# A change to a kernel

A Trainium2 kernel in Tile for eight cores. Each change is traced through the code before it is run; then its result is given, and at the end why.

## The inputs

From the reference program:

~~~python
D_MODEL = 1024
BATCH = 1
SEQ = 512
DEPTH = 1
CHUNK = 64
N_HEADS = 8
HEAD_DIM = 64
D_ATTN = N_HEADS * HEAD_DIM
LEFT_CHUNKS = 8
BAND = (LEFT_CHUNKS + 1) * CHUNK
REL_CLIP = 128
N_REL = 2 * REL_CLIP + 1
D_CONV = D_MODEL // 2
CONV_W = 31
N_BRANCH = 2
D_IN = 2 * D_CONV + 3 * D_ATTN + N_BRANCH * D_MODEL
PEER_HEADS = 8
PEER_NKEYS = 128
PEER_N = PEER_NKEYS * PEER_NKEYS
PEER_DQ = 256
PEER_DH = PEER_DQ // 2
PEER_TOPK = 16
PEER_BLOCK = 128
EPS = 1e-6
NEG_INF = -1e30
kernel_name = 'hybrid_conv_chunkattn_peer_adaln'
_drawn_inputs = setup_float32
def setup_float32(seed: int = 0) -> dict:
    key = jax.random.key(0)
    ks = jax.random.split(key, 24)
    f32 = jnp.float32
    def nrm(k, shape, scale):
        return jax.random.normal(k, shape, f32) * scale
    L, D = DEPTH, D_MODEL
    return {
        'x': nrm(ks[0], (BATCH, SEQ, D), 1.0),
        'c': nrm(ks[1], (BATCH, D), 1.0),
        'w_ada': nrm(ks[2], (L, D, 6 * D), 0.5 * D ** -0.5),
        'b_ada': nrm(ks[3], (L, 6 * D), 0.02),
        'norm1_g': 1.0 + nrm(ks[4], (L, D), 0.1),
        'norm2_g': 1.0 + nrm(ks[5], (L, D), 0.1),
        'w_in': nrm(ks[6], (L, D, D_IN), D ** -0.5),
        'conv_dw': nrm(ks[7], (L, CONV_W, D_CONV), CONV_W ** -0.5),
        'conv_b': nrm(ks[8], (L, D_CONV), 0.02),
        'conv_ln_g': 1.0 + nrm(ks[9], (L, D_CONV), 0.1),
        'conv_ln_b': nrm(ks[10], (L, D_CONV), 0.02),
        'w_conv_out': nrm(ks[11], (L, D_CONV, D), D_CONV ** -0.5),
        'q_norm_g': 1.0 + nrm(ks[12], (L, HEAD_DIM), 0.1),
        'k_norm_g': 1.0 + nrm(ks[13], (L, HEAD_DIM), 0.1),
        'rel_bias': nrm(ks[14], (L, N_HEADS, N_REL), 0.5),
        'w_attn_out': nrm(ks[15], (L, D_ATTN, D), D_ATTN ** -0.5),
        'w_out': nrm(ks[16], (L, D, D), D ** -0.5),
        'peer_wq': nrm(ks[17], (L, D, PEER_HEADS * PEER_DQ), D ** -0.5),
        'peer_keys': nrm(ks[18], (L, PEER_HEADS, 2, PEER_NKEYS, PEER_DH), PEER_DH ** -0.5),
        'peer_u': nrm(ks[19], (L, PEER_N, D), D ** -0.5),
        'peer_v': nrm(ks[20], (L, PEER_N, D), PEER_HEADS ** -0.5),
    }
def setup_float32(seed=0):
    import zlib
    import numpy as np
    out = dict(_drawn_inputs(seed))
    spreads = {}
    factors = {'b_ada': 4.096,
     'norm1_g': 4.14,
     'norm2_g': 2.697,
     'conv_b': 8.0,
     'conv_ln_g': 4.216,
     'conv_ln_b': 23.077,
     'q_norm_g': 8.0,
     'k_norm_g': 8.0,
     'rel_bias': 4.995}
    for name, (base, spread) in spreads.items():
        noise = np.random.default_rng([zlib.crc32(name.encode()), seed]).standard_normal(out[name].shape)
        drawn = base * np.exp(spread * noise) if base else spread * noise
        out[name] = __import__('jax').numpy.asarray(drawn.astype(out[name].dtype))
    for name, factor in factors.items():
        out[name] = (out[name] * factor).astype(out[name].dtype)
    return out
def setup_inputs():
    return {k: jnp.asarray(v).astype(jnp.bfloat16) for k, v in setup_float32(0).items()}
~~~

## The kernel

This version passes the check below. Parts that the changes do not touch are left out, as marked.

~~~python
from concourse import mybir
import concourse.bass as bass
from concourse.masks import make_identity
BF = mybir.dt.bfloat16
F32 = mybir.dt.float32
U32 = mybir.dt.uint32
ALU = mybir.AluOpType
AF = mybir.ActivationFunctionType
AX = mybir.AxisListType
EN = mybir.EngineType
GROUPS = [list(range(8))]
EPS = 1e-6
NEG = -3.0e38
def input_shard_spec():
    eight = ("core_a", "core_b", "hbm")
    return {
        "peer_u": (None, eight, None),
        "peer_v": (None, eight, None),
    }
def kernel(tc, ins, outs):
    nc = tc.nc
    V, S, T, P, Q = nc.vector, nc.scalar, nc.tensor, nc.gpsimd, nc.sync
    def exchange(dst, src, **kw):
        red = "reduce" in kw
        with tc.collective(replica_groups=GROUPS, shared_outs=[dst], shared_ins=[src] if red else [], sems=1) as cc:
            (r,) = cc.sems
            inc = cc.remote_dma_broadcast_einops(dst, src, remote_sem=r, **kw)
            cc.wait_inc(r, inc, acquire=[dst], acquire_for_writing=[src] if red else [])
    def exchanges(*parts):
        with tc.collective(replica_groups=GROUPS, shared_outs=[p[0] for p in parts], sems=len(parts)) as cc:
            incs = []
            for (dst, src, kw), r in zip(parts, cc.sems):
                incs.append((r, cc.remote_dma_broadcast_einops(dst, src, remote_sem=r, **kw), dst))
            for r, inc, dst in incs:
                cc.wait_inc(r, inc, acquire=[dst])
    x, w_in = ins["x"], ins["w_in"]
    with tc.sbuf_pool(name="const", bufs=1) as cst, tc.sbuf_pool(name="big", bufs=1) as big, \
            tc.psum_pool(name="ps", bufs=8) as psp, tc.tile_pool(name="dr", bufs=1, space=bass.MemoryType.DRAM) as drp, \
            tc.manual_schedule(engines={EN.PE, EN.Activation, EN.DVE, EN.SP, EN.Pool}):
        def bank(dt=F32):
            return psp.tile([128, 512] if dt == F32 else [128, 1024], dt, tag="b", name="b")
        wa = big.tile([128, 16384], BF, tag="r1", name="xa")
# ... lines 43 to 47 left out
        ust = big.tile([128, 16, 1024], BF, tag="r2", name="ust")
        wy = big.tile([128, 16, 1024], BF, tag="wv", name="wy")
        wco, wao, wot = wy[:, 0:4, :], wy[:, 4:8, :], wy[:, 8:16, :]
        wqh = cst.tile([128, 8, 256], BF, name="wqh")
        keyT = cst.tile([128, 2, 128], BF, name="keyT")
        fr = tc.sbuf_pool(name="front", bufs=1)
        frp = fr.__enter__()
        ccol = frp.tile([128, 8], BF, name="ccol")
        S.dma_start(out=ccol[:], in_=ins["c"][0, :].rearrange("(p b) -> p b", b=8))
        epst = cst.tile([128, 1], F32, name="epst")
        V.memset(epst[:], EPS)
        dmy = cst.tile([128, 1], F32, name="dmy")
        S.activation(out=dmy[:], in_=epst[:], func=AF.Tanh)
        S.dma_start(out=xt[:, 2, :], in_=x[0, 256:384, :])
        brows = frp.tile([56, 128], BF, name="brows")
        brows2 = frp.tile([16, 128], BF, name="brows2")
        rows_of = lambda n: ins[n][0, :].rearrange("(b p) -> b p", p=128)
        S.dma_start(out=brows[0:48, :], in_=rows_of("b_ada"))
        S.dma_start(out=brows[48:56, :], in_=rows_of("norm1_g"))
        ident = cst.tile([128, 128], BF, name="ident")
        make_identity(nc, ident[:])
        rb = frp.tile([1, 257], BF, name="rb")
        ppid = nc.gpsimd.partition_id()
        P.dma_start(out=rb[:], in_=ins["rel_bias"][0, bass.ds(ppid, 1), :])
        flip = cst.tile([128, 128], BF, name="flip")
        P.memset(flip[:], 0.0)
        P.affine_select(out=flip[:], in_=flip[:], compare_op=ALU.not_equal, fill=1.0, base=-127,
                        pattern=[[1, 128]], channel_multiplier=1)
        cw = frp.tile([16, 2, 64], BF, name="cw")
        P.memset(cw[:], 0.0)
        def load_x(t):
            Q.dma_start(out=xt[:, t, :], in_=x[0, 128 * t:128 * t + 128, :])
        def load_ada(h):
            w = 256 + 256 * h
            Q.dma_start(out=wad[h], in_=ins["w_ada"][0, :, bass.ds(pid * w + 2048 * h, w)].rearrange("(p b) n -> p b n", b=8))
# ... lines 83 to 87 left out
        Q.dma_start(out=cw[0:15, :, :], in_=ins["conv_dw"][0, 0:30, bass.ds(pid * 64, 64)].rearrange("(a b) c -> a b c", b=2))
        Q.dma_start(out=cw[15:16, 0, :], in_=ins["conv_dw"][0, 30:31, bass.ds(pid * 64, 64)])
        def wcol(dst, base, n):
            Q.dma_start(out=dst, in_=w_in[0, :, bass.ds(pid * n + base, n)].rearrange("(b p) n -> p b n", p=128))
        for j in range(2):
            wcol(wqkv[:, :, 64 * j:64 * j + 64], 1024 + 512 * j, 64)
        qkg = frp.tile([128, 2, 64], BF, name="qkg")
        for j, n in enumerate(("q_norm_g", "k_norm_g")):
            P.dma_start(out=qkg[:, j, :], in_=ins[n][0:1, :].to_broadcast([128, 64]))
        P.dma_start(out=brows2[0:8, :], in_=rows_of("norm2_g"))
        P.dma_start(out=brows2[8:12, :], in_=rows_of("conv_ln_g"))
        P.dma_start(out=brows2[12:16, :], in_=rows_of("conv_ln_b"))
        cbrow = frp.tile([1, 64], BF, name="cbrow")
        xoT = frp.tile([128, 8, 4, 16], F32, name="xoT")
        kst = frp.tile([128, 2, 128], BF, name="kst")
        def loads_a():
            for j in range(2):
                wcol(wab[:, :, 64 * j:64 * j + 64], 512 * j, 64)
            for j in range(2):
                wcol(wgt[:, :, 128 * j:128 * j + 128], 2560 + 1024 * j, 128)
            load_ada(1)
            Q.dma_start(out=fdr[:], in_=frow[:])
            Q.dma_start(out=cbrow[:], in_=ins["conv_b"][0:1, bass.ds(pid * 64, 64)])
            load_u(0)
            fap = fdr[:]
            Q.dma_start(out=mb[:], in_=bass.AP(fap.tensor, fap.offset, [[1, 128], [1, 512]]))
            Q.dma_start(out=wao, in_=ins["w_attn_out"][0].rearrange("(b p) n -> p b n", p=128))
        def load_wot(j, n):
            Q.dma_start(out=wot[:, j:j + n, :], in_=ins["w_out"][0, 128 * j:128 * (j + n), :].rearrange("(b p) n -> p b n", p=128))
        def load_u(i, n=4):
            Q.dma_start(out=ust[:, i:i + n, :],
                        in_=ins["peer_u"][0, 128 * i:128 * (i + n), :].rearrange("(i j) d -> j i d", j=128))
        def loads_b():
            load_wot(7, 1)
            load_u(4, 1)
            load_u(5, 1)
            load_u(6, 2)
            Q.dma_start(out=kst[:], in_=ins["peer_keys"][0, bass.ds(pid, 1)].rearrange("h z k d -> k (h z) d"))
            load_u(8, 1)
            load_u(9, 1)
            load_u(10, 2)
            load_u(12, 1)
            Q.dma_start(out=wqh[:], in_=ins["peer_wq"][0, :, bass.ds(pid * 256, 256)].rearrange("(b p) n -> p b n", p=128))
        identf = cst.tile([128, 128], F32, name="identf")
        V.tensor_copy(out=identf[:], in_=ident[:])
        onesf = cst.tile([128, 128], F32, name="onesf")
        V.memset(onesf[:], 1.0)
        onesb = cst.tile([128, 128], BF, name="onesb")
        V.memset(onesb[:], 1.0)
        meanb = cst.tile([128, 128], BF, name="meanb")
        V.memset(meanb[:], 1.0 / 1024)
        mhalf = cst.tile([128, 1], F32, name="mhalf")
        V.memset(mhalf[:], -0.5)
        cf = frp.tile([128, 3, 8], F32, name="cf")
        chl = frp.tile([128, 8, 2], BF, name="chl")
        S.activation(out=cf[:, 0, :], in_=ccol[:], func=AF.Tanh, scale=0.5)
        S.activation(out=dmy[:], in_=epst[:], func=AF.Sqrt)
        V.scalar_tensor_tensor(out=cf[:, 1, :], in0=cf[:, 0, :], scalar=1.0, in1=ccol[:], op0=ALU.add, op1=ALU.mult)
        V.tensor_scalar(out=cf[:, 2, :], in0=cf[:, 1, :], scalar1=0.5, scalar2=None, op0=ALU.mult)
        V.tensor_copy(out=chl[:, :, 0], in_=cf[:, 2, :])
        V.tensor_tensor(out=chl[:, :, 1], in0=cf[:, 2, :], in1=chl[:, :, 0], op=ALU.subtract)
        fdr = drp.tile([1, 640], BF, name="fdr")
        mb = frp.tile([128, 512], BF, name="mb")
        frow = frp.tile([1, 640], BF, name="frow")
        rc = frp.tile([128, 2], BF, name="rc")
        f1 = tc.sbuf_pool(name="f1", bufs=1)
        f1p = f1.__enter__()
        ss = frp.tile([128, 4], F32, name="ss")
        rs = frp.tile([128, 2, 4], F32, name="rs")
        rh = frp.tile([128, 4], BF, name="rh")
        junk = f1p.tile([128, 1024], BF, tag="rsb", name="junk")
        dg = f1p.tile([128, 8, 128], BF, tag="dg", name="dg")
        xT = ust[:, 8:12, :].rearrange("p i d -> p (i d)").rearrange("p (b l) -> p b l", b=8)
        def turn_x(t, copy):
            pt = bank(BF)
            for b in range(8):
                T.transpose(pt[:, 128 * b:128 * b + 128], xt[:, t, 128 * b:128 * b + 128], ident[:])
            copy(out=xT[:, :, 128 * t:128 * t + 128], in_=pt[:].rearrange("p (b l) -> p b l", b=8))
        def square(t):
            S.activation(out=junk[:], in_=xt[:, t, :], func=AF.Square, accum_out=ss[:, t:t + 1])
        def modcols(h, summed=True):
            n = 2 + 2 * h
            pm = bank()
            for k in range(n):
                for b in range(8):
                    T.matmul(pm[:, 2 * k:2 * k + 2], lhsT=wad[h][:, b, 128 * k:128 * k + 128], rhs=chl[:, b, :], start=b == 0, stop=b == 7)
            if not summed:
                return pm
            mc = frp.tile([128, n], F32, name="mc%d" % h)
            V.tensor_reduce(out=mc[:], in_=pm[:, 0:2 * n].rearrange("p (k z) -> p k z", z=2), axis=AX.X, op=ALU.add)
            return mc
        pdm = bank()
        def warm(n, w=512):
            for k in range(n):
                T.matmul(pdm[:, 0:w], lhsT=ident[:], rhs=xt[:, 0, 0:w], start=True, stop=True)
        square(0)
        square(2)
        V.scalar_tensor_tensor(out=wa[:, 2048:3072], in0=xt[:, 1, :], scalar=1.0, in1=xt[:, 1, :], op0=ALU.mult, op1=ALU.mult, accum_out=ss[:, 1:2])
# ... lines 186 to 191 left out
        modx = cst.tile([128, 8, 2], F32, name="modx")
        exchange(modx[:], mc[:], repeat="R p f -> S p R f")
        V.tensor_copy(out=wqkv[0:1, 0, 128:129], in_=mc[0:1, 0:1])
        wcol(wqkv[:, :, 128:192], 2048, 64)
        turn_x(2, V.tensor_copy)
        square(3)
        S.activation(out=rs[:, 0, :], in_=ss[:], func=AF.Sqrt, scale=1.0 / 1024, bias=epst[:])
        pt = bank(BF)
        T.transpose(pt[:, 0:56], brows[:], ident[0:56, 0:56])
        bc = cst.tile([128, 72], F32, name="bc")
        V.tensor_copy(out=bc[:, 0:56], in_=pt[:, 0:56])
        turn_x(3, S.copy)
        mod = cst.tile([128, 48], F32, name="mod")
        a1 = cst.tile([128, 8], F32, name="a1")
        V.tensor_tensor(out=mod[:, 0:16], in0=modx[:].rearrange("p r f -> p (r f)"), in1=bc[:, 0:16], op=ALU.add)
        V.scalar_tensor_tensor(out=a1[:], in0=mod[:, 8:16], scalar=1.0, in1=bc[:, 48:56], op0=ALU.add, op1=ALU.mult)
        for k in range(2):
            T.transpose(pt[:, 100 + 2 * k:101 + 2 * k], rb[:, 128 - 128 * k:256 - 128 * k], ident[0:1, 0:1])
        V.tensor_copy(out=rc[:], in_=pt[:, 100:104].rearrange("p (a b) -> p a b", b=2)[:, :, 0])
        T.transpose(pt[:, 64:80], brows2[:], ident[0:16, 0:16])
        pt0 = pt
        T.transpose(pt[:, 80:96], cw[:].rearrange("a b c -> a (b c)"), ident[0:16, 0:16])
        warm(3)
        psm = bank()
        for k in range(2):
            T.matmul(psm[0:1, 128 * k:128 * k + 128], lhsT=rc[:, k:k + 1], rhs=flip[:], start=True, stop=True)
        id2 = frp.tile([128, 64], BF, name="id2")
        P.tensor_tensor(out=id2[:], in0=ident[:, 0:64], in1=ident[:, 64:128], op=ALU.add)
        dtap = frp.tile([128, 16, 64], BF, name="dtap")
        V.reciprocal(out=rs[:, 0, :], in_=rs[:, 0, :])
        V.tensor_copy(out=rh[:], in_=rs[:, 0, :])
        V.tensor_tensor(out=rs[:, 1, :], in0=rs[:, 0, :], in1=rh[:], op=ALU.subtract)
        P.tensor_tensor(out=dg[:], in0=ident[:].unsqueeze(1).to_broadcast([128, 8, 128]),
                        in1=rs[:].rearrange("p z t -> p (z t)").unsqueeze(2).to_broadcast([128, 8, 128]), op=ALU.mult)
        P.tensor_copy(out=xoT[:], in_=xT.rearrange("p b (t s k) -> p b t s k", t=4, s=8)[:, :, :, bass.ds(ppid, 1), :].rearrange("p b t s k -> p b t (s k)"))
        qk = frp.tile([128, 4, 128], F32, name="qk")
        vv = frp.tile([128, 4, 64], BF, name="vv")
        bis = frp.tile([128, 192], F32, name="bis")
        hh = f1p.tile([128, 8, 512], BF, name="hh")
        with tc.sbuf_pool(name="hp", bufs=1) as hp:
            whi = hp.tile([128, 8, 192], BF, name="whi")
            wlo = hp.tile([128, 8, 128], BF, name="wlo")
            shl = hp.tile([128, 2, 8], BF, name="shl")
            rbs = hp.tile([128, 512], F32, name="rbs")
            prb, pbi = bank(), bank()
            pq = [bank() for _ in range(4)]
            def wide(b):
                xs = hp.tile([128, 512], F32, name="xs", bufs=3)
                if b in (5, 7):
                    P.tensor_tensor(out=xs[:], in0=xT[:, b, :], in1=rbs[:], op=ALU.mult)
                else:
                    V.tensor_tensor(out=xs[:], in0=xT[:, b, :], in1=prb[:], op=ALU.mult)
                if b == 7:
                    P.tensor_scalar(out=hh[:, b, :], in0=xs[:], scalar1=a1[:, b:b + 1], scalar2=mod[:, b:b + 1], op0=ALU.mult, op1=ALU.add)
                else:
                    S.activation(out=hh[:, b, :], in_=xs[:], func=AF.Identity, scale=a1[:, b:b + 1], bias=mod[:, b:b + 1])
            for b in range(8):
                S.activation(out=whi[:, b, :], in_=wqkv[:, b, :], func=AF.Copy, scale=a1[:, b:b + 1])
            for b in range(8):
                V.scalar_tensor_tensor(out=wlo[:, b, :], in0=wqkv[:, b, 0:128], scalar=a1[:, b:b + 1], in1=whi[:, b, 0:128], op0=ALU.mult, op1=ALU.subtract)
                if b == 0:
                    wtap = hp.tile([128, 16], F32, name="wtap")
                    V.tensor_scalar(out=wtap[:], in0=pt[:, 80:96], scalar1=0.5, scalar2=None, op0=ALU.mult)
                    P.tensor_tensor(out=dtap[:], in0=id2[:].unsqueeze(1).to_broadcast([128, 16, 64]),
                                    in1=wtap[:].unsqueeze(2).to_broadcast([128, 16, 64]), op=ALU.mult)
                if b == 1:
                    V.tensor_copy(out=shl[:, 0, :], in_=mod[:, 0:8])
                    V.tensor_tensor(out=shl[:, 1, :], in0=mod[:, 0:8], in1=shl[:, 0, :], op=ALU.subtract)
                for t in range(4):
                    T.matmul(pq[t][:, 0:192], lhsT=xT[:, b, 128 * t:128 * t + 128], rhs=whi[:, b, :], start=b == 0, stop=False)
                    T.matmul(pq[t][:, 0:128], lhsT=xT[:, b, 128 * t:128 * t + 128], rhs=wlo[:, b, :], start=False, stop=b == 7)
                if b == 1:
                    for t in range(4):
# ... lines 265 to 282 left out
        ssq = frp.tile([128, 8], F32, name="ssq")
        sq = f1p.tile([128, 8, 64], F32, tag="rsb", name="sq")
# ... lines 285 to 287 left out
        iom = cst.tile([128, 128, 16], BF, name="iom")
        a2 = cst.tile([128, 8], F32, name="a2")
        ga1 = cst.tile([128, 8], F32, name="ga1")
        f2 = tc.sbuf_pool(name="f2", bufs=1, reuse_waits="tile")
        f2p = f2.__enter__()
        gq = f2p.tile([128, 64], F32, name="gq")
        P.tensor_tensor(out=gq[:], in0=qkg[:, 0, :], in1=qkg[:, 1, :], op=ALU.mult)
        P.tensor_scalar(out=gq[:], in0=gq[:], scalar1=0.125, scalar2=None, op0=ALU.mult)
        pm2 = modcols(1, False)
        pab = bank()
        for b in range(8):
            T.matmul(pab[:], lhsT=wab[:, b, :], rhs=hh[:, b, :], start=b == 0, stop=b == 7)
        qk8 = qk[:].rearrange("p t (a d) -> p (t a) d", a=2)
        V.tensor_tensor(out=sq[:, 4:8, :], in0=qk8[:, 4:8, :], in1=qk8[:, 4:8, :], op=ALU.mult)
        V.tensor_reduce(out=ssq[:, 4:8], in_=sq[:, 4:8, :], axis=AX.X, op=ALU.add)
        rq = f2p.tile([128, 4, 2], F32, name="rq")
        S.activation(out=rq[:].rearrange("p t a -> p (t a)"), in_=ssq[:], func=AF.Sqrt, scale=1.0 / 64, bias=epst[:])
        mc2 = frp.tile([128, 4], F32, name="mc2")
        V.tensor_reduce(out=mc2[:], in_=pm2[:, 0:8].rearrange("p (k z) -> p k z", z=2), axis=AX.X, op=ALU.add)
        modx2 = cst.tile([128, 8, 4], F32, name="modx2")
        V.tensor_copy(out=bc[:, 56:72], in_=pt0[:, 64:80])
        for t in range(2):
            V.scalar_tensor_tensor(out=vv[:, t, :], in0=pq[t][:, 128:192], scalar=rs[:, 0, t:t + 1], in1=bis[:, 128:192], op0=ALU.mult, op1=ALU.add)
        V.reciprocal(out=rq[:], in_=rq[:])
        u2 = frp.tile([128, 544], BF, name="u2")
        P.memset(u2[:], 0.0)
        tb = f1p.tile([64, 512], F32, tag="dg", name="tb")
        S.activation(out=tb[:], in_=pab[64:128, :], func=AF.Tanh, scale=0.5)
        qn = f2p.tile([128, 2, 4, 64], F32, name="qn")
        hl5 = f2p.tile([128, 4, 5, 64], BF, name="hl5")
        qk4 = qk[:].rearrange("p t (a d) -> p t a d", a=2)
        P.tensor_tensor(out=qn[:, 0], in0=qk4[:, :, 0, :], in1=rq[:, :, 0:1].to_broadcast([128, 4, 64]), op=ALU.mult)
        P.tensor_copy(out=hl5[:, :, 0, :], in_=qn[:, 0])
        P.tensor_tensor(out=hl5[:, :, 1, :], in0=qn[:, 0], in1=hl5[:, :, 0, :], op=ALU.subtract)
        V.tensor_tensor(out=qn[:, 1], in0=qk4[:, :, 1, :], in1=gq[:].unsqueeze(1).to_broadcast([128, 4, 64]), op=ALU.mult)
        V.tensor_tensor(out=qn[:, 1], in0=qn[:, 1], in1=rq[:, :, 1:2].to_broadcast([128, 4, 64]), op=ALU.mult)
        V.tensor_copy(out=hl5[:, :, 2, :], in_=qn[:, 1])
        V.tensor_copy(out=hl5[:, :, 3, :], in_=hl5[:, :, 2, :])
        V.tensor_tensor(out=hl5[:, :, 4, :], in0=qn[:, 1], in1=hl5[:, :, 2, :], op=ALU.subtract)
        gr = frp.tile([128, 8, 2, 64], BF, name="gr")
        send = frp.tile([128, 2, 4, 64], BF, name="send")
        recv = frp.tile([64, 2, 8, 64], BF, name="recv")
        for t in range(2, 4):
            V.scalar_tensor_tensor(out=vv[:, t, :], in0=pq[t][:, 128:192], scalar=rs[:, 0, t:t + 1], in1=bis[:, 128:192], op0=ALU.mult, op1=ALU.add)
        gs = frp.tile([128, 2, 512], BF, name="gs")
        def gate(j, pg=None, b0=0, b1=8):
            pg = pg or bank()
            for b in range(b0, b1):
                T.matmul(pg[:], lhsT=wgt[:, b, 128 * j:128 * j + 128], rhs=hh[:, b, :], start=b == 0, stop=b == 7)
            return pg
        def gate_act(j, pg):
            S.activation(out=gs[:, j, :].rearrange("p (s t k) -> p s t k", s=8, t=4),
                         in_=pg[:].rearrange("p (t s k) -> p s t k", t=4, s=8), func=AF.Tanh, scale=0.5)
        pg0 = gate(0)
        P.tensor_copy(out=wco[0:1, 0, 0:1], in_=hl5[0:1, 0, 1, 0:1])
        Q.dma_start(out=wco, in_=ins["w_conv_out"][0].rearrange("(b p) n -> p b n", p=128))
        load_wot(0, 2)
        load_wot(2, 3)
        both = tc.collective(replica_groups=GROUPS, shared_outs=[modx2[:], recv[:, 1], recv[:, 0], gr[:]], sems=4)
        cc = both.__enter__()
        incs = [cc.remote_dma_broadcast_einops(modx2[:], mc2[:], remote_sem=cc.sems[0], repeat="R p f -> S p R f")]
        qkT = f2p.tile([128, 3, 512], BF, name="qkT")
        for j in (1, 2, 0):
            w = 64 if j == 2 else 128
            pt = bank(BF)
            for t in range(4):
                T.transpose(pt[0:w, 128 * t:128 * t + 128], hl5[:, t, 2 * j:2 * j + w // 64, :].rearrange("p a d -> p (a d)"), ident[:])
            (S.copy if j == 2 else V.tensor_copy)(out=qkT[0:w, j, :], in_=pt[0:w, 0:512])
        gate_act(0, pg0)
        pg1 = gate(1, None, 0, 4)
        ut = big.tile([128, 8, 16, 128], BF, tag="ut", name="ut")
        ublk = iter(range(16))
        def turned(i=None):
            i = next(ublk) if i is None else i
            pu = bank(BF)
            for b in range(8):
                T.transpose(pu[:, 128 * b:128 * b + 128], ust[:, i, 128 * b:128 * b + 128], ident[:])
            return i, pu
        def settle(p, e):
            i, pu = p
            (V.tensor_copy if e == "v" else S.copy)(out=ut[:, :, i, :], in_=pu[:].rearrange("p (b e) -> p b e", b=8))
        pr = wa[:, 0:2048].rearrange("p (t n) -> p t n", t=4)
        st = f2p.tile([128, 4, 3], F32, name="st")
        pcv = bank()
        def conv(t):
            for p in range(16):
                T.matmul(pcv[:, 64 * t:64 * t + 64], lhsT=u2[:, 128 * t + 2 * p:128 * t + 2 * p + 128], rhs=dtap[:, p, :], start=p == 0, stop=False)
            T.matmul(pcv[:, 64 * t:64 * t + 64], lhsT=onesb[0:1, :], rhs=cbrow[:], start=False, stop=True)
        V.memset(mb[64:128, 448:512], -1.0e30)
        def score(t):
            n = 128 * t + 128
            psc = bank()
            T.matmul(psc[:, 0:n], lhsT=qkT[:, 0, 128 * t:n], rhs=qkT[:, 1, 0:n], start=True, stop=False)
            T.matmul(psc[:, 0:n], lhsT=qkT[0:64, 0, 128 * t:n], rhs=qkT[0:64, 2, 0:n], start=False, stop=False)
            T.matmul(psc[:, 0:n], lhsT=flip[:], rhs=mb[:, 512 - n:512], start=False, stop=True)
            V.tensor_reduce(out=st[:, t, 0:1], in_=psc[:, 0:n], axis=AX.X, op=ALU.max, negate=True)
            S.activation(out=pr[:, t, 0:n], in_=psc[:, 0:n], func=AF.Exp, bias=st[:, t, 0:1], accum_out=st[:, t, 1:2])
        pT = wa[:, 6144:8192].rearrange("p (t k n) -> p t k n", t=4, k=4)
        def turn(t):
            pt = bank(BF)
            for k in range(t + 1):
                T.transpose(pt[:, 128 * k:128 * k + 128], pr[:, t, 128 * k:128 * k + 128], ident[:])
            V.tensor_copy(out=pT[:, t, 0:t + 1, :], in_=pt[:, 0:128 * t + 128].rearrange("p (k q) -> p k q", q=128))
        score(0)
        V.scalar_tensor_tensor(out=u2[0:64, 30:542], in0=tb[:], scalar=1.0, in1=pab[0:64, :], op0=ALU.add, op1=ALU.mult)
        P.tensor_copy(out=u2[64:128, 29:541], in_=u2[0:64, 30:542])
# ... lines 394 to 401 left out
        S.copy(out=send[:, 1], in_=pcv[:, 0:256].rearrange("p (t c) -> p t c", t=4))
        turn(2)
        turn(3)
        po = bank()
        for t in range(4):
            for k in range(t + 1):
                T.matmul(po[:, 64 * t:64 * t + 64], lhsT=pT[:, t, k, :], rhs=vv[:, k, :], start=k == 0, stop=k == t)
        V.reciprocal(out=st[:, :, 2], in_=st[:, :, 1])
        V.tensor_tensor(out=send[:, 0], in0=po[:, 0:256].rearrange("p (t c) -> p t c", t=4),
                        in1=st[:, :, 2:3].to_broadcast([128, 4, 64]), op=ALU.mult)
        gate_act(1, gate(1, pg1, 4, 8))
        pus = [turned()]
        settle(pus.pop(0), "s")
        a2a = "R (S k) t c -> S (t k) R c"
        for z in (1, 0):
            incs.append(cc.remote_dma_broadcast_einops(recv[:, z], send[:, z], remote_sem=cc.sems[2 - z], rearrange=a2a))
            P.tensor_copy(out=wot[0:1, 6 - z, 0:1], in_=send[0:1, z, 0, 0:1])
            load_wot(6 - z, 1)
        cc.wait_inc(cc.sems[1], incs[1], acquire=[recv[:, 1]])
        f2.__exit__(None, None, None)
        f1.__exit__(None, None, None)
        f2 = tc.sbuf_pool(name="f3", bufs=1, reuse_waits="tile")
        f2p = f2.__enter__()
        bns = f2p.tile([64, 6], F32, name="bns")
        mv = f2p.tile([64, 4], F32, name="mv")
        rc_, ra_ = recv[:, 1].rearrange("p r c -> p (r c)"), recv[:, 0].rearrange("p r c -> p (r c)")
        V.bn_stats(out=bns[:], in_=rc_)
        V.bn_aggr(out=mv[:, 0:2], in_=bns[:])
        P.tensor_scalar(out=mv[:, 2:3], in0=mv[:, 1:2], scalar1=EPS, scalar2=None, op0=ALU.add)
        P.tensor_tensor(out=mv[:, 3:4], in0=mv[:, 2:3], in1=mhalf[0:64, :], op=ALU.pow)
        cc.wait_inc(cc.sems[0], incs[0], acquire=[modx2[:]])
        cc.wait_inc(cc.sems[2], incs[2], acquire=[recv[:, 0]])
        inc = cc.remote_dma_broadcast_einops(gr[:], gs[:], remote_sem=cc.sems[3], rearrange="R p g (S l) -> S p R g l")
        P.tensor_copy(out=wot[0:1, 7, 0:1], in_=gs[0:1, 1, 0:1])
        loads_b()
        cc.wait_inc(cc.sems[3], inc, acquire=[gr[:]])
        both.__exit__(None, None, None)
        x1p = cst.tile([128, 8, 4, 32], F32, name="x1p")
        P.memset(x1p[:], 0.0)
        h2a = cst.tile([128, 4, 8, 2, 64], BF, name="h2a")
        hx = [h2a[:, n].rearrange("p r b l -> p r (b l)") for n in range(4)]
        both = tc.collective(replica_groups=GROUPS, shared_outs=hx, sems=4)
        cc = both.__enter__()
        gather = lambda o, f, r: cc.remote_dma_broadcast_einops(o, f, remote_sem=r, repeat="R p f -> S p R f")
        zc = f2p.tile([64, 512], BF, name="zc")
        pa = bank(BF)
        for j in range(4):
            T.transpose(pa[:, 64 * j:64 * j + 64], ra_[:, 128 * j:128 * j + 128], ident[0:64, 0:64])
        aT = f2p.tile([128, 4, 64], BF, name="aT")
        V.tensor_scalar(out=zc[:], in0=rc_, scalar1=mv[:, 0:1], scalar2=mv[:, 3:4], op0=ALU.subtract, op1=ALU.mult)
        V.tensor_copy(out=aT[:], in_=pa[:, 0:256].rearrange("p (j l) -> p j l", j=4))
        pus = [turned()]
        pz = bank(BF)
        for j in range(4):
            T.transpose(pz[:, 64 * j:64 * j + 64], zc[:, 128 * j:128 * j + 128], ident[0:64, 0:64])
        pya, pyc = bank(), [bank(), bank()]
        for d in range(8):
            for j in range(4):
                T.matmul(pya[:, 64 * d:64 * d + 64], lhsT=wao[:, j, 128 * d:128 * d + 128], rhs=aT[:, j, :], start=j == 0, stop=j == 3)
        pus.append(turned())
        lnb = lambda z: bc[:, 64 + 4 * z:68 + 4 * z].unsqueeze(2).to_broadcast([128, 4, 64])
        tz = f2p.tile([128, 4, 64], F32, name="tz")
        vz = f2p.tile([128, 4, 64], F32, name="vz")
        V.tensor_tensor(out=vz[:], in0=pz[:, 0:256].rearrange("p (j l) -> p j l", j=4), in1=lnb(0), op=ALU.mult)
        V.tensor_tensor(out=vz[:], in0=vz[:], in1=lnb(1), op=ALU.add)
        S.activation(out=tz[:], in_=vz[:], func=AF.Tanh, scale=0.5)
        yT = f2p.tile([128, 4, 64], BF, name="yT")
        V.scalar_tensor_tensor(out=yT[:], in0=tz[:], scalar=1.0, in1=vz[:], op0=ALU.add, op1=ALU.mult)
# ... lines 470 to 472 left out
        m1 = f2p.tile([128, 8, 64], F32, name="m1")
        m2 = f2p.tile([128, 8, 64], F32, name="m2")
        mg = f2p.tile([128, 8, 64], BF, name="mg")
        v8 = lambda t: t[:, 0:512].rearrange("p (d l) -> p d l", d=8)
        V.scalar_tensor_tensor(out=m2[:], in0=gr[:, :, 1, :], scalar=1.0, in1=v8(pya), op0=ALU.add, op1=ALU.mult)
        for n in range(2):
            h = slice(4 * n, 4 * n + 4)
            V.scalar_tensor_tensor(out=m1[:, h], in0=gr[:, h, 0, :], scalar=1.0, in1=pyc[n][:, 0:256].rearrange("p (d l) -> p d l", d=4), op0=ALU.add, op1=ALU.mult)
        V.scalar_tensor_tensor(out=mg[:], in0=m1[:], scalar=0.5, in1=m2[:], op0=ALU.mult, op1=ALU.add)
        settle(pus.pop(0), "s")
        S.activation(out=dmy[:], in_=epst[:], func=AF.Sqrt)
# ... lines 484 to 487 left out
        V.tensor_tensor(out=mod[:, 16:48], in0=modx2[:].rearrange("p r f -> p (r f)"), in1=bc[:, 16:48], op=ALU.add)
        V.scalar_tensor_tensor(out=a2[:], in0=mod[:, 32:40], scalar=1.0, in1=bc[:, 56:64], op0=ALU.add, op1=ALU.mult)
        V.tensor_scalar(out=ga1[:], in0=mod[:, 16:24], scalar1=0.5, scalar2=None, op0=ALU.mult)
        gdr = drp.tile([1, 1024], F32, name="gdr")
        load_u(13, 1)
        pw = [bank(), bank()]
        for d in range(8):
            for j in range(8):
                T.matmul(pw[d // 4][:, 64 * (d % 4):64 * (d % 4) + 64], lhsT=wot[:, j, 128 * d:128 * d + 128], rhs=mg[:, j, :], start=j == 0, stop=j == 7)
        x1T = f2p.tile([128, 8, 64], F32, name="x1T")
        bch = lambda t, n: t[:, 4 * n:4 * n + 4].unsqueeze(2).to_broadcast([128, 4, 64])
        s1 = f2p.tile([128, 8, 64], BF, name="s1")
        for n in range(2):
            h = slice(4 * n, 4 * n + 4)
            V.tensor_tensor(out=m1[:, h], in0=pw[n][:, 0:256].rearrange("p (d l) -> p d l", d=4), in1=bch(ga1, n), op=ALU.mult)
            V.tensor_tensor(out=x1T[:, h], in0=m1[:, h], in1=xoT[:, h].rearrange("p b t k -> p b (t k)"), op=ALU.add)
            S.activation(out=s1[:, h], in_=x1T[:, h], func=AF.Square)
        pus += [turned() for _ in range(3)]
        pss = bank()
        for d in range(8):
            T.matmul(pss[:, 0:64], lhsT=meanb[:], rhs=s1[:, d, :], start=d == 0, stop=d == 7)
        for n in range(2):
            V.tensor_tensor(out=m2[:, 4 * n:4 * n + 4], in0=x1T[:, 4 * n:4 * n + 4], in1=bch(a2, n), op=ALU.mult)
        P.tensor_copy(out=x1p[:, :, :, 0:16], in_=x1T[:].rearrange("p d (t k) -> p d t k", t=4))
        r2 = f2p.tile([128, 64], F32, name="r2")
        S.activation(out=r2[:], in_=pss[:, 0:64], func=AF.Sqrt, bias=epst[:])
        while pus:
            settle(pus.pop(0), "s")
        V.reciprocal(out=r2[:], in_=r2[:])
        h2 = cst.tile([128, 8, 64], BF, name="h2")
        incs = []
        for n in range(4):
            h = slice(2 * n, 2 * n + 2)
            V.tensor_tensor(out=m1[:, h], in0=m2[:, h], in1=r2[:].unsqueeze(1).to_broadcast([128, 2, 64]), op=ALU.mult)
            V.tensor_tensor(out=h2[:, h], in0=m1[:, h], in1=mod[:, 24 + 2 * n:26 + 2 * n].unsqueeze(2).to_broadcast([128, 2, 64]), op=ALU.add)
            incs.append(gather(hx[n], h2[:, h].rearrange("p b l -> p (b l)"), cc.sems[n]))
        for n in range(4):
            cc.wait_inc(cc.sems[n], incs[n], acquire=[hx[n]])
        both.__exit__(None, None, None)
        ga2 = cst.tile([128, 1024], F32, name="ga2")
        def utr(last, engines):
            for e in engines:
                i = next(ublk)
                settle(turned(i), e)
                if i == last:
                    break
        utr(9, "svsvsvvsvsvs")
        x1k = cst.tile([128, 1024], F32, name="x1k")
        for n in range(2):
            px = bank()
            for j in range(4):
                T.transpose(px[:, 128 * j:128 * j + 128], x1p[:, 4 * n + j].rearrange("p t k -> p (t k)"), identf[:])
            S.copy(out=x1k[:, 512 * n:512 * n + 512], in_=px[:])
        pk = bank(BF)
        for j in range(2):
            T.transpose(pk[:, 128 * j:128 * j + 128], kst[:, j, :], ident[:])
        V.tensor_copy(out=keyT[:], in_=pk[:, 0:256].rearrange("p (a b) -> p a b", a=2))
        utr(12, "vsvsvsv")
        f2.__exit__(None, None, None)
        fr.__exit__(None, None, None)
        with tc.sbuf_pool(name="ex", bufs=1, reuse_waits="tile") as ex, tc.sbuf_pool(name="lp", bufs=1, reuse_waits="tile") as lp:
            vt = big.tile([128, 16, 1024], BF, tag="wv", name="vt")
            P.tensor_copy(out=ust[0:1, 14, 0:1], in_=h2a[0:1, 0, 0, 0, 0:1])
            load_u(14, 2)
            P.tensor_copy(out=vt[0:1, 0, 0:1], in_=h2a[0:1, 0, 0, 0, 0:1])
# ... lines 553 to 556 left out
            gap = gdr[:]
            Q.dma_start(out=ga2[:], in_=bass.AP(gap.tensor, gap.offset, [[0, 128], [1, 1024]]))
            h2t = [h2a[:, b // 2, :, b % 2, :].rearrange("p r (t k) -> p t r k", t=4) for b in range(8)]
            qT = ex.tile([128, 2, 512], BF, name="qT")
            pqq = [bank(), bank()]
            for b in range(8):
                for z in range(2):
# ... lines 564 to 569 left out
            for g in range(2):
                ps = bank()
                for t in (2 * g, 2 * g + 1):
                    for z in range(2):
                        c = 256 * (t % 2) + 128 * z
                        T.matmul(ps[:, c:c + 128], lhsT=qT[:, z, 128 * t:128 * t + 128], rhs=keyT[:, z, :], start=True, stop=True)
                psc.append(ps)
            A = ust[:, 0:8, :].rearrange("p i d -> p (i d)").rearrange("p (i t) -> p i t", i=16)
            oh = ust[:, 8:16, :].rearrange("p i d -> p (i d)").rearrange("p (a z n k) -> p a z n k", a=2, z=2, n=128)
            xw = big.tile([128, 2, 4, 8, 16, 16], BF, tag="r1", name="xw")
            def act(i):
                pa = bank()
                for b in range(8):
                    T.matmul(pa[:], lhsT=ut[:, b, i, :], rhs=h2t[b], start=b == 0, stop=b == 7)
                S.activation(out=A[:, i, :], in_=pa[:], func=AF.Gelu)
            rows = [(0, 1, 16), (1, 1, 8), (2, 1, 5), (3, 1, 4), (4, 1, 3), (5, 3, 2), (8, 8, 1)]
            stm = ex.tile([128, 16, 16], BF, name="stm")
            dsm = ex.tile([128, 16, 16], BF, name="dsm")
            P.iota(iom[:], pattern=[[1, 128], [0, 16]], base=0, channel_multiplier=0, allow_small_or_imprecise_dtypes=True)
            pos, last = 0, 0
            for a0, na, nb in rows:
# ... lines 591 to 595 left out
            def route(tiles, mid):
                nt = len(tiles)
                m = 2 * nt
                sv = lp.tile([128, m, 16], F32, name="sv")
                si = lp.tile([128, m, 16], U32, name="si")
                ws_ = [lp.tile([128, 128], F32, name="wk%d" % j, bufs=1) for j in range(m)]
                src = lambda j: psc[tiles[j // 2] // 2][:, 256 * (tiles[j // 2] % 2) + 128 * (j % 2):][:, 0:128]
                for j in range(m):
                    V.max(out=sv[:, j, 0:8], in_=src(j))
# ... lines 605 to 613 left out
                cand = lp.tile([128, nt, 50], F32, name="cand")
# ... lines 615 to 621 left out
                sf = lp.tile([128, m, 16], BF, name="sf")
                P.tensor_copy(out=sf[:], in_=si[:])
                sf4 = sf[:].rearrange("p (h z) a -> p h z a", z=2)
                dl = lp.tile([128, nt, 16], BF, name="dl")
                P.tensor_copy(out=dl[:, :, 0:1], in_=sf4[:, :, 0, 0:1])
                P.tensor_tensor(out=dl[:, :, 1:16], in0=sf4[:, :, 0, 1:16], in1=sf4[:, :, 0, 0:15], op=ALU.subtract)
                dlm = lp.tile([128, nt, 16, 16], BF, name="dlm")
                P.tensor_copy(out=dlm[:], in_=dl[:].unsqueeze(3).to_broadcast([128, nt, 16, 16]))
                sfm = lp.tile([128, nt, 16, 16], BF, name="sfm")
                P.tensor_copy(out=sfm[:], in_=sf4[:, :, 1, :].unsqueeze(3).to_broadcast([128, nt, 16, 16]))
                top = lp.tile([128, nt, 16], F32, name="top")
                ti = lp.tile([128, nt, 16], U32, name="ti")
                wc = lp.tile([128, nt, 50], F32, name="wc")
# ... lines 635 to 640 left out
                e = lp.tile([128, nt, 16], F32, name="e")
                es = lp.tile([128, 2, nt], F32, name="es")
                V.tensor_tensor(out=e[:], in0=top[:], in1=top[:, :, 0:1].to_broadcast([128, nt, 16]), op=ALU.subtract)
                mid()
                S.activation(out=e[:], in_=e[:], func=AF.Exp)
# ... lines 646 to 649 left out
                L = lp.tile([128, nt, 3, 16], BF, name="L")
                tf = lp.tile([128, nt, 16], BF, name="tf")
                V.tensor_copy(out=tf[:], in_=ti[:])
                g4 = [128, nt, 16, 16]
                ge = lp.tile(g4, BF, name="ge")
                pd = lp.tile(g4, BF, name="pd")
                bk = lp.tile([128, nt, 16], BF, name="bk")
                over = lambda t: t.unsqueeze(2).to_broadcast(g4)
                const = lambda t: t.unsqueeze(1).to_broadcast(g4)
                ak = "p h a k -> p h k a"
                V.tensor_tensor(out=ge[:], in0=over(tf[:]), in1=const(stm[:]), op=ALU.is_ge)
                V.tensor_tensor(out=pd[:], in0=ge[:], in1=const(dsm[:]), op=ALU.mult)
                with nc.allow_low_precision(reason="sums of key indices below 128 are exact"):
                    V.tensor_reduce(out=bk[:], in_=pd[:].rearrange(ak), axis=AX.X, op=ALU.add)
                    V.tensor_tensor(out=pd[:], in0=ge[:], in1=dlm[:], op=ALU.mult)
                    V.tensor_reduce(out=L[:, :, 0, :], in_=pd[:].rearrange(ak), axis=AX.X, op=ALU.add)
                    V.tensor_tensor(out=bk[:], in0=tf[:], in1=bk[:], op=ALU.subtract)
                    V.tensor_tensor(out=ge[:], in0=over(bk[:]), in1=const(iom[:, 0:16, :]), op=ALU.is_equal)
                    V.tensor_tensor(out=pd[:], in0=ge[:], in1=sfm[:], op=ALU.mult)
# ... lines 669 to 672 left out
                lr = lp.tile([16 * nt, 8, 48], BF, name="lr")
                exchange(lr[:], L[:].rearrange("p t q c -> p t (q c)"), rearrange="R (S k) t f -> S (t k) R f")
                return lr
            def lists(tiles, lr):
                n = 16 * len(tiles)
                pl = bank(BF)
                ls = lp.tile([n, 3, 8, 16], BF, name="ls")
                V.tensor_copy(out=ls[:], in_=lr[:].rearrange("p r (q c) -> p q r c", q=3))
                for q in range(3):
                    T.transpose(pl[:, n * q:n * q + n], ls[:, q].rearrange("p r c -> p (r c)"), ident[0:n, 0:n])
                lt = lp.tile([128, 3, n], BF, name="lt")
                V.tensor_copy(out=lt[:], in_=pl[:, 0:3 * n].rearrange("p (q l) -> p q l", q=3))
                return lt
            def onehots(t, lt, c):
                oi, oj = oh[:, t % 2, 0], oh[:, t % 2, 1]
                mid = lambda q: lt[:, q, 16 * c:16 * c + 16].unsqueeze(1).to_broadcast([128, 128, 16])
                V.tensor_tensor(out=oj, in0=iom[:], in1=mid(1), op=ALU.is_equal)
                V.tensor_tensor(out=oi, in0=iom[:], in1=mid(0), op=ALU.is_equal)
                V.tensor_tensor(out=oi, in0=oi, in1=mid(2), op=ALU.mult)
            def spread(t):
                oi, oj = oh[:, t % 2, 0], oh[:, t % 2, 1]
                for g in range(4):
                    pw = bank()
                    for q in range(4):
                        k = 4 * g + q
                        T.matmul(pw[:, 128 * q:128 * q + 128], lhsT=oj[:, :, k], rhs=oi[:, :, k], start=True, stop=True)
                    S.copy(out=xw[:, 0, t, :, :, 4 * g:4 * g + 4], in_=pw[:].rearrange("p (t c i) -> p c i t", t=4, c=8))
                f = lambda a: a.rearrange("p r i l -> p r (i l)")
                exchange(f(xw[:, 1, t]), f(xw[:, 0, t]), rearrange="R p S f -> S p R f")
            def gated(t, i0=0, i1=16):
                av = A[:, i0:i1, 128 * t:128 * t + 128].rearrange("p i (r k) -> p i r k", r=8)
                V.tensor_tensor(out=av, in0=av, in1=xw[:, 1, t, :, i0:i1].rearrange("p r i k -> p i r k"), op=ALU.mult)
            red = ex.tile([128, 1024], BF, name="red")
            fib = ex.tile([128, 1024], BF, name="fib")
            own = lambda a, t: a[32 * t:32 * t + 16, :]
            def down(t, n, w=512):
                acc = bank()
                for i in range(16):
                    T.matmul(acc[:, 0:w], lhsT=A[:, i, 128 * t:128 * t + 128], rhs=vt[:, i, w * n:w * n + w], start=i == 0, stop=i == 15)
                return acc
            def reduced(t, accs, cols):
                part = lp.tile([128, 1024], BF, name="part", bufs=2)
                for c, acc in zip(cols, accs):
                    V.tensor_tensor(out=part[:, c:c + 512], in0=acc[:], in1=ga2[:, c:c + 512], op=ALU.mult)
                c = slice(cols[0], cols[-1] + 512)
                exchange(own(red, t)[:, c], part[:, c], reduce="R (S k) d -> S k d", op=ALU.add)
            def final(t, c0=0, c1=1024):
                c = slice(c0, c1)
                V.tensor_tensor(out=own(fib, t)[:, c], in0=own(red, t)[:, c], in1=own(x1k, t)[:, c], op=ALU.add)
                ev = every[32 * t:32 * t + 16, :, c]
                exchange(ev, own(fib, t)[:, c], repeat="R p f -> S p R f")
                Q.dma_start(out=outs[0][0, 128 * t:128 * t + 128, c].rearrange("(r k) d -> k r d", r=8), in_=ev)
            nxt = iter(range(16))
            acts = lambda n: [act(next(nxt)) for _ in range(n)]
            def mid():
                acts(7)
                utr(15, "ssss")
            lr = route([0, 1, 2, 3], mid)
            acts(3)
            lt = lists([0, 1, 2, 3], lr)
            acts(1)
            every = big.tile([128, 8, 1024], BF, tag="ut", name="every")
            onehots(0, lt, 0)
            acts(2)
            spread(0)
            onehots(1, lt, 1)
            acts(3)
            spread(1)
            gated(0, 0, 12)
            gated(0, 12, 16)
            a00 = down(0, 0)
            onehots(2, lt, 2)
            spread(2)
            a01 = down(0, 1)
            gated(1)
            onehots(3, lt, 3)
            a10 = down(1, 0)
            reduced(0, [a00, a01], [0, 512])
            spread(3)
            a11 = down(1, 1)
            gated(2)
            final(0)
            a20 = down(2, 0)
            reduced(1, [a10, a11], [0, 512])
            a21 = down(2, 1)
            gated(3)
            final(1)
            b0 = down(3, 0)
            reduced(2, [a20, a21], [0, 512])
            b1 = [down(3, 2 + n, 256) for n in range(2)]
            part = lp.tile([128, 1024], BF, name="part", bufs=2)
            halves = [slice(0, 512), slice(512, 1024)]
            ev = [every[96:112, :, c] for c in halves]
            rd, fb, xk = ([own(a, 3)[:, c] for c in halves] for a in (red, fib, x1k))
            pp = [part[:, c] for c in halves]
            scatter = lambda n, r: cc.remote_dma_broadcast_einops(rd[n], pp[n], remote_sem=r, reduce="R (S k) d -> S k d", op=ALU.add)
            gather = lambda o, f, r: cc.remote_dma_broadcast_einops(o, f, remote_sem=r, repeat="R p f -> S p R f")
            V.tensor_tensor(out=pp[0], in0=b0[:], in1=ga2[:, 0:512], op=ALU.mult)
            V.tensor_tensor(out=own(fib, 2), in0=own(red, 2), in1=own(x1k, 2), op=ALU.add)
            e2 = every[64:80, :, :]
            with tc.collective(replica_groups=GROUPS, shared_outs=[e2, rd[0]], shared_ins=[pp[0]], sems=2) as cc:
                ig = gather(e2, own(fib, 2), cc.sems[0])
                ir = scatter(0, cc.sems[1])
                cc.wait_inc(cc.sems[0], ig, acquire=[e2])
                cc.wait_inc(cc.sems[1], ir, acquire=[rd[0]], acquire_for_writing=[pp[0]])
            Q.dma_start(out=outs[0][0, 256:384, :].rearrange("(r k) d -> k r d", r=8), in_=e2)
            for n in range(2):
                V.tensor_tensor(out=part[:, 512 + 256 * n:768 + 256 * n], in0=b1[n][:, 0:256], in1=ga2[:, 512 + 256 * n:768 + 256 * n], op=ALU.mult)
            V.tensor_tensor(out=fb[0], in0=rd[0], in1=xk[0], op=ALU.add)
            store = lambda n: Q.dma_start(out=outs[0][0, 384:512, halves[n]].rearrange("(r k) d -> k r d", r=8), in_=ev[n])
            with tc.collective(replica_groups=GROUPS, shared_outs=[rd[1]] + ev, shared_ins=[pp[1]], sems=3) as cc:
                ir = scatter(1, cc.sems[0])
                i0 = gather(ev[0], fb[0], cc.sems[1])
                cc.wait_inc(cc.sems[0], ir, acquire=[rd[1]], acquire_for_writing=[pp[1]])
                V.tensor_tensor(out=fb[1][:, 0:352], in0=rd[1][:, 0:352], in1=xk[1][:, 0:352], op=ALU.add)
                P.tensor_tensor(out=fb[1][:, 352:512], in0=rd[1][:, 352:512], in1=xk[1][:, 352:512], op=ALU.add)
                i1 = gather(ev[1], fb[1], cc.sems[2])
                cc.wait_inc(cc.sems[1], i0, acquire=[ev[0]])
                store(0)
                cc.wait_inc(cc.sems[2], i1, acquire=[ev[1]])
                store(1)
~~~

## The check

Each version is built for the chip and then run in the instruction-level simulator with its race detector on. The run must end, and the outputs must be finite and agree with the reference within bounds. A version can fail by a data race, a semaphore race, a deadlock, NaN or inf, wrong values, a read of memory that it has not written, or a refusal by the build. The simulator fills memory that was never written with NaN and refuses most reads of bytes that still belong to an earlier tile. Tile gives a tile its slot at its first write; tiles of one tag take their slots in the order in which the code first writes them, while other ready work may be reordered; a deadlock over slots is found when the kernel is built.

## Change 1, to the kernel above

~~~diff
--- before.py
+++ after.py
@@ -361,7 +361,9 @@
             i = next(ublk) if i is None else i
             pu = bank(BF)
             for b in range(8):
-                T.transpose(pu[:, 128 * b:128 * b + 128], ust[:, i, 128 * b:128 * b + 128], ident[:])
+                for r in (0, 64):
+                    for c in (0, 64):
+                        T.transpose(pu[c:c + 64, 128 * b + r:128 * b + r + 64], ust[r:r + 64, i, 128 * b + c:128 * b + c + 64], ident[r:r + 64, r:r + 64])
             return i, pu
         def settle(p, e):
             i, pu = p
~~~

### Trace

1. One hunk, inside `turned`. The eight `T.transpose` calls of 128×128 per block become thirty-two 64×64 transposes, over b in 0..7, r in (0, 64), c in (0, 64). Touched: the tile `pu` from `bank(BF)` ([128, 1024] bf16, 2 KiB per partition, one bank of tag "b"), `ust[:, i, :]` as input and `ident` as moving operand. No semaphore, tag, pool or tile shape changes. `settle`, `utr` and the callers are as before.

2. Does the index arithmetic still give the full transpose? The original gives `pu[m, 128b+n] = ust[n, i, 128b+m]`. For b=0, r=0, c=0: `pu[0:64, 0:64]` from `ust[0:64, i, 0:64]`. For r=0, c=64: `pu[64:128, 0:64]` from `ust[0:64, i, 64:128]`. For r=64, c=0: `pu[0:64, 64:128]` from `ust[64:128, i, 0:64]`. A middle trip, b=3, r=64, c=64: `pu[64:128, 448:512]` from `ust[64:128, i, 448:512]`. The last, b=7, r=64, c=64: `pu[64:128, 960:1024]`. In each, output partitions are input columns and output columns are input rows. The four quarters tile each 128×128 block once, so the values agree.

3. Is the identity operand right? `ident[r:r + 64, r:r + 64]` at r=64 is the lower diagonal block, again a 64×64 identity, starting at partition 64 like `ust[64:128, ...]`. Contraction partitions match. `make_identity(nc, ident[:])` writes all 128 partitions long before. Closed.

4. Are the shapes and dtypes legal? Input, identity and output are bf16. Starts are 0 or 64, both legal tile positions: row tile from the SBUF start, column tile from the PSUM start. The output has unit step, 64 elements, and a byte start of 2·(128b+r), a multiple of 128. The Trainium skill's pairwise rule for 2-byte transposes is met: even runs on a 4-byte boundary. Each run stays in one bank, the last ending at byte 2048.

5. Does a later transpose's clear of the written-bits harm an earlier one? These transposes overwrite and never accumulate, and nothing accumulates in `pu`. Clearing removes bits, not data. Closed.

6. Does the evacuation still wait? `settle` reads `pu[:]` whole on DVE or ACT, which depends on all thirty-two writes. They are TensorE instructions of one queue, and their tile is traced as before. The next user of the bank waits for that read. No removed wait.

7. What orders the transposes against each other? For b=0 the PE stream is (r0,c0), (r0,c64), (r64,c0), (r64,c64). (r0,c0) drives array rows 0–63 and writes partitions 0–63 of bank `pu`, bytes 0–127. (r64,c0) drives rows 64–127 and writes partitions 0–63 of the same bank, bytes 128–255. These are different row tiles of one 64×64 tiling mode, the same bank, the same quadrants 0 and 1. The same holds for (r0,c64) and (r64,c64) in quadrants 2 and 3.

8. Is queue order enough for that pair? The Trainium skill's PSUM page says different row tiles cannot access one bank at the same time, that the ISA does not restrict it, and that software must synchronise them; such writes into one bank × quadrant were measured to raise the collision error. Its tensor page has small tiles in distinct row groups running concurrently, started about 4 ns apart. Tile gives two TensorE instructions queue order only, and excepts exactly row tiles of one bank. Disjoint bytes do not help, since the guard is by bank × quadrant.

9. Could something between them separate the pair? Between (r0,c0) and (r64,c0) stands only (r0,c64), another PE instruction, with no semaphore and no other engine. The next block's (r0,c0) follows the previous (r64,c64) after none at all: partitions 0–63 against 64–127, but it still follows (r64,c0) into quadrants 0 and 1 by two instructions. Every call repeats it, starting with `pus = [turned()]` before `for z in (1, 0)`; `utr` runs it up to block 15. One `pu = bank(BF)` per call means both row tiles share the bank.

10. Do printed PE instructions elsewhere already pair disjoint row tiles in a bank? The scores use `qkT[0:64, 0, ...]` after a 128-row matmul, whose rows overlap. The small transposes use `ident[0:16, 0:16]` or `ident[0:64, 0:64]`, all starting at row 0. The change therefore introduces the first row tile at 64, and nothing printed shows such pairs accepted.

11. Weighing: indices, identity, legality and evacuation hold, so finite wrong values or a refusal are secondary. The unordered writes of row tiles 0 and 64 into one bank × quadrant occur in every `turned` call. The forecast is a PSUM bank conflict between PE writes, reported as a race.

Verdict before the run: it fails with a data race (chance of passing: 10 in 100).

### Result

The version failed with a data race.

~~~text
concourse.bass_interp.WorkerRaceCondition: Worker process crashed during simulation: 1 (exit code 1), 2 (exit code 1), 3 (exit code 1), 4 (exit code 1), 5 (exit code 1), 6 (exit code 1), 7 (exit code 1), 8 (exit code 1)
Worker 1 raised bass_rust.PsumBankConflict: PSUM bank conflict (core 0): PE WRITE(b_729) and the earlier PE WRITE(b_729) both use PSUM bank 4, partitions 0-31, and nothing orders them: the earlier instruction is PE instruction #640 and engine PE is only synchronized with PE instructions through #610. PSUM collision: two Tensor Engine matmuls from different row tiles (stationary operands at SBUF partitions 0 and 64, tiling mode 64x64) write the same PSUM bank quadrant (partitions 0-63 and 0-63) without ordering. The PE array runs different row tiles of one tiling mode concurrently; on trn2 this [cut]
Prior Instruction I-730 :  PE Matmult out=[dt.bfloat16@b_729_set:[[1024, 64], [1, 64]]] in=[dt.bfloat16@ident_126_set:[[128, 64], [1, 64]], dt.bfloat16@ust_108_set:[[16384, 64], [1, 64]]] start_tensor_calc=True stop_tensor_calc=True is_transpose=True tile_size=(64, 64) tile_position=(0, 0) ldweights=False  layer=timed_kernel
Current Instruction I-732 :  PE Matmult out=[dt.bfloat16@b_729_set+64:[[1024, 64], [1, 64]]] in=[dt.bfloat16@ident_126_set+8256:[[128, 64], [1, 64]], dt.bfloat16@ust_108_set+1048576:[[16384, 64], [1, 64]]] start_tensor_calc=True stop_tensor_calc=True is_transpose=True tile_size=(64, 64) tile_position=(64, 0) ldweights=False  layer=timed_kernel
Prior Instruction Traceback:
File "kernel.py", line 415, in kernel
pus = [turned()]
File "kernel.py", line 366, in turned
T.transpose(pu[c:c + 64, 128 * b + r:128 * b + r + 64], ust[r:r + 64, i, 128 * b + c:128 * b + c + 64], ident[r:r + 64, r:r + 64])
~~~

## Trying a fix

Steps 7 and 8 found this: I-730 is tile (0, 0), I-732 tile (64, 0), both writing `b_729`, bank 4, with PE synchronized only through #610. The repair puts a cross-engine wait between row passes; a second bank per call would strain the eight slots.

~~~diff
--- before.py
+++ after.py
@@ -361,12 +361,14 @@
             i = next(ublk) if i is None else i
             pu = bank(BF)
-            for b in range(8):
-                for r in (0, 64):
+            for r in (0, 64):
+                for b in range(8):
                     for c in (0, 64):
                         T.transpose(pu[c:c + 64, 128 * b + r:128 * b + r + 64], ust[r:r + 64, i, 128 * b + c:128 * b + c + 64], ident[r:r + 64, r:r + 64])
+                if r == 0:
+                    V.tensor_copy(out=ut[:, :, i, 0:64], in_=pu[:].rearrange("p (b e) -> p b e", b=8)[:, :, 0:64])
             return i, pu
         def settle(p, e):
             i, pu = p
-            (V.tensor_copy if e == "v" else S.copy)(out=ut[:, :, i, :], in_=pu[:].rearrange("p (b e) -> p b e", b=8))
+            (V.tensor_copy if e == "v" else S.copy)(out=ut[:, :, i, 64:128], in_=pu[:].rearrange("p (b e) -> p b e", b=8)[:, :, 64:128])
         pr = wa[:, 0:2048].rearrange("p (t n) -> p t n", t=4)
         st = f2p.tile([128, 4, 3], F32, name="st")
~~~

The DVE copy waits for all sixteen row-0 transposes, and the row-64 pass waits for that copy because Tile serializes two engines on one bank, even on disjoint columns. The two copies fill disjoint halves of `ut`, and the bank count is unchanged. The main risk is that the read does not order the later disjoint writes; a wait cycle is unlikely, since every new wait follows program order. Chance of passing: 85 in 100.

The patched version passed the check.

The pass confirms that the DVE read of `pu` orders the row-64 pass after the row-0 pass; the eight-slot worry about a second bank was not tested, and the patched version was not run on a chip. It cures the fault and keeps all 64×64 pieces. It gives up overlap of the two row tiles, and `settle`'s engine choice now covers only half of each block. `utr` is mended through `turned`.

## Why change 1 failed

The rule is on the Trainium skill's PSUM page: different row tiles of one tiling mode may not write one bank quadrant unordered, whatever the columns. Before the change every transpose in `turned` used all 128 rows, so no second row tile existed and queue order was enough. A chip would be harmed: that page measured error 1004, or silently wrong sums for very narrow matmuls. This kernel was not run on one.

The trace in hindsight. The forecast was right, and steps 7 and 8 decided it.

Step 10's list of small transposes is incomplete: the printed code also uses `ident[0:56, 0:56]` and `ident[0:1, 0:1]`. These start at row 0 too, so its conclusion stands. The result settles its doubt whether the checker accepts such pairs. The build did not refuse the quarters, as step 4 held. The failing run did not reach the values; the patched version keeps the same 64×64 transposes and agrees with the reference, as steps 2 and 3 said.

To carry over. When transposes or matmuls run as smaller array tiles of one tiling mode, whether or not they are pieces of one product, check whether two with different row starts write the same PSUM bank and quadrant. Queue order on the PE does not order them, even at disjoint columns.
